# A change to a kernel

A Trainium2 kernel in raw Bass. Each change is traced through the code before it is run; then its result is given, and at the end why.

## The inputs

From the reference program:

~~~python
D_MODEL = 1024
BATCH = 1
SEQ = 512
DEPTH = 1
ATTN_HEAD_DIM = 64
ATTN_WIDTH = D_MODEL // 2
ATTN_HEADS = ATTN_WIDTH // ATTN_HEAD_DIM
GLA_HEADS = 4
GLA_VAL_WIDTH = D_MODEL // 2
GLA_KEY_WIDTH = GLA_VAL_WIDTH // 2
GLA_DK = GLA_KEY_WIDTH // GLA_HEADS
GLA_DV = GLA_VAL_WIDTH // GLA_HEADS
GLA_GATE_RANK = 16
GLA_TAU = 16.0
GLA_CHUNK = 64
MIX_WIDTH = ATTN_WIDTH + GLA_VAL_WIDTH
IN_SPLITS = (ATTN_WIDTH, ATTN_WIDTH, ATTN_WIDTH,
             GLA_KEY_WIDTH, GLA_KEY_WIDTH, GLA_VAL_WIDTH, GLA_VAL_WIDTH, 2 * GLA_GATE_RANK)
IN_WIDTH = sum(IN_SPLITS)
DILATED_BRANCHES = ((128, 1), (512, 4), (2048, 16))
HALF_SPAN = 64
T5_BUCKETS = 32
T5_MAX_DISTANCE = 1024
NEG_INF = -1e30
N_EXPERTS = 32
TOP_K = 4
D_FF = D_MODEL
SWIGLU_LIMIT = 7.0
SWIGLU_ALPHA = 1.702
MOE_BLOCK = 128
NORM_EPS = 1e-5
kernel_name = "hybrid_dilated_attn_gla_moe_encoder"
_drawn_inputs = setup_inputs
def setup_inputs(seed: int = 0) -> dict:
    key = jax.random.key(seed)
    ks = jax.random.split(key, 20)
    f32 = jnp.float32
    nrm = lambda k, shape, s: jax.random.normal(k, shape, f32) * s
    return {
        "x": nrm(ks[0], (BATCH, SEQ, D_MODEL), 1.0),
        "norm1_g": 1.0 + nrm(ks[1], (DEPTH, D_MODEL), 0.02),
        "w_in": nrm(ks[2], (DEPTH, D_MODEL, IN_WIDTH), D_MODEL ** -0.5),
        "rel_bias": nrm(ks[3], (T5_BUCKETS, ATTN_HEADS), 0.5),
        "gla_wg_fwd": nrm(ks[4], (DEPTH, GLA_GATE_RANK, GLA_KEY_WIDTH), GLA_GATE_RANK ** -0.5),
        "gla_bg_fwd": nrm(ks[5], (DEPTH, GLA_KEY_WIDTH), 0.1),
        "gla_wg_bwd": nrm(ks[6], (DEPTH, GLA_GATE_RANK, GLA_KEY_WIDTH), GLA_GATE_RANK ** -0.5),
        "gla_bg_bwd": nrm(ks[7], (DEPTH, GLA_KEY_WIDTH), 0.1),
        "gla_norm_g": 1.0 + nrm(ks[8], (DEPTH, GLA_VAL_WIDTH), 0.02),
        "w_out": nrm(ks[9], (DEPTH, MIX_WIDTH, D_MODEL), MIX_WIDTH ** -0.5),
        "norm2_g": 1.0 + nrm(ks[10], (DEPTH, D_MODEL), 0.02),
        "router_w": nrm(ks[11], (DEPTH, D_MODEL, N_EXPERTS), D_MODEL ** -0.5),
        "router_b": nrm(ks[12], (DEPTH, N_EXPERTS), 0.01),
        "moe_w1": nrm(ks[13], (DEPTH, N_EXPERTS, D_MODEL, 2 * D_FF), D_MODEL ** -0.5),
        "moe_b1": nrm(ks[14], (DEPTH, N_EXPERTS, 2 * D_FF), 0.01),
        "moe_w2": nrm(ks[15], (DEPTH, N_EXPERTS, D_FF, D_MODEL), D_FF ** -0.5),
        "moe_b2": nrm(ks[16], (DEPTH, N_EXPERTS, D_MODEL), 0.01),
        "final_g": 1.0 + nrm(ks[17], (D_MODEL,), 0.02),
    }
def setup_inputs(seed=0):
    import zlib
    import numpy as np
    out = dict(_drawn_inputs(seed))
    spreads = {}
    factors = {'moe_b1': 8.0, 'moe_b2': 8.0, 'final_g': 2.874}
    for name, (base, spread) in spreads.items():
        noise = np.random.default_rng([zlib.crc32(name.encode()), seed]).standard_normal(out[name].shape)
        drawn = base * np.exp(spread * noise) if base else spread * noise
        out[name] = __import__('jax').numpy.asarray(drawn.astype(out[name].dtype))
    for name, factor in factors.items():
        out[name] = (out[name] * factor).astype(out[name].dtype)
    return out
~~~

## The kernel

This version passes the check below. Parts that the changes do not touch are left out, as marked.

~~~python
from contextlib import ExitStack
import numpy as np
import concourse.bass as bass
from concourse import mybir
F32 = mybir.dt.float32
I32 = mybir.dt.int32
U32 = mybir.dt.uint32
ALU = mybir.AluOpType
ACT = mybir.ActivationFunctionType
AX = mybir.AxisListType
P = 128
D, SEQ = 1024, 512
NT, NK = SEQ // P, D // P
HA, DH = 8, 64
NP = HA // 2
HG, DK, DV = 4, 64, 128
CH = 64
NCH = SEQ // CH
RANK, TAU = 16, 16.0
IN_W = 3104
OFF_AQ, OFF_AK, OFF_AV, OFF_GQK, OFF_GV, OFF_GO, OFF_GZ = 0, 512, 1024, 1536, 2048, 2560, 3072
EPS = 1e-5
E, TOPK, FF = 32, 4, 1024
NF = FF // P
LIMIT, ALPHA = 7.0, 1.702
SLOTS = 96
MAXB = E + SEQ * TOPK // SLOTS
COLS = MAXB + 2
GR = 32
NG = SLOTS // GR
NJ = P // GR
THR = (SEQ - 1) // SLOTS
PAD = 4096
NEG = -1e30
REL = 1024
TW = SEQ + 3 * P
CI, CU, CO, CIO, CTH = 0, 128, 256, 384, 480
NCF = CTH + THR
CSEL = 0
CTK = CSEL + NG * P
CJ = CTK + NT * TOPK
NCL = CJ + 1
V1, V2, VB, VG, NV = 0, 8, 16, 20, 24
def shape_constants():
    cf, cl = np.zeros((P, NCF), np.float32), np.zeros((P, NCL), np.float32)
    cf[:, CI:CI + P] = np.eye(P)
    cf[:, CU:CU + P] = np.triu(np.ones((P, P)), 1)
    cf[:, CO:CO + P] = 1.0
    cf[:, CIO:CTH] = np.arange(CTH - CIO)
    cf[:, CTH:CTH + THR] = SLOTS * np.arange(1, THR + 1)
    p = np.arange(P)
    for g in range(NG):
        cl[:, CSEL + g * P:CSEL + (g + 1) * P] = p[:, None] == GR * g + p[None, :] % GR
    cl[:, CTK:CTK + NT * TOPK] = np.repeat(P * np.arange(NT), TOPK)[None, :] + p[:, None] - PAD
    cl[:, CJ] = NJ * PAD + p // GR
    s, c = np.arange(P)[:, None], np.arange(P)[None, :]
    same = s // CH == c // CH
    ci = np.zeros((P, 2 * P), np.int32)
    ci[:, 0:P] = same & (s <= c)
    ci[:, P:2 * P] = same & (s >= c)
    rel = (SEQ - 1) - np.arange(REL)
    n = np.abs(rel)
    nb, exact = 16, 8
    large = exact + (np.log(np.maximum(n, 1).astype(np.float32) / exact)
                     / np.log(1024 / exact) * (nb - exact)).astype(np.int32)
    bucket = np.where(rel > 0, nb, 0) + np.where(n < exact, n, np.minimum(large, nb - 1))
    count = sum(((rel % d == 0) & (n <= 64 * d)).astype(np.int32) for d in (1, 4, 16))
    oh = np.zeros((33, REL), np.float32)
    oh[bucket, np.arange(REL)] = 1.0
    oh[32] = np.where(count > 0, np.log(np.maximum(count, 1).astype(np.float32)), NEG)
    return cf, cl, ci, oh
ATTENTION_ORDER = (("s", 2), ("pt", 0), ("pt", 1), ("gT", 0), ("pv", 0), ("s", 3), ("pt", 2), ("pv", 1),
                   ("pv", 2), ("pt", 3), ("pv", 3))
def pre_jobs():
    jobs = [(("vec",), "v"), (("rel", 0), "v"), (("rel", 1), "a")]
    jobs += [(("nT", k), "va"[k % 2]) for k in range(NK)]
    jobs += [(("gqk", c), "a") for c in range(4)]
    jobs += [(("gz",), "v")] + [(("gate", i), "v") for i in range(4)]
    jobs += [(("gv", t), "a") for t in range(NT)] + [(("go", t), "a") for t in range(NT)]
    jobs += [(("aqk", c), "a") for c in range(8)] + [(("av", t), "a") for t in range(NT)]
    jobs += [(("s", hh, t), "v") for t in range(NT) for hh in range(2)]
    jobs += [(("kst", i), "a") for i in range(4)]
    jobs += [(("ds", i, par), "v") for i in range(4) for par in ((1, 0) if i < 2 else (0, 1))]
    jobs += [(("s", 2 + hh, t), "v") for t in range(NT) for hh in range(2)]
    for t in range(NT):
        jobs += [(("at", t, par), "v") for par in range(2)]
        if t:
            jobs += [(("o", t - 1, par), "a") for par in range(2)]
    jobs += [(("o", NT - 1, par), "a") for par in range(2)]
    for kind, i in ATTENTION_ORDER:
        if kind == "s":
            jobs += [(("s", 2 * i + hh, t), "v") for t in range(NT) for hh in range(2)]
        if kind == "pt":
            jobs += [(("pt", 2 * i + hh, kb), "vaaa"[kb]) for hh in range(2) for kb in range(NT)]
        if kind == "pv":
            jobs += [(("pv", i), "a")]
        if kind == "gT":
            jobs += [(("gT", h), "a") for h in range(HG)]
    for t in range(NT + 2):
        if t < NT:
            jobs += [(("wo", t, n), "v") for n in range(2)]
        if t >= 2:
            jobs += [(("lg", t - 2), "v")]
        if 1 <= t <= NT:
            jobs += [(("hT", t - 1, q), "va"[q]) for q in range(2)]
    jobs += [(("total",), "v"), (("rank",), "v"), (("tab",), "v"), (("gmT",), "a"), (("rep",), "v")]
    return jobs
def encoder_block(nc, x, norm1_g, norm2_g, bg_f, bg_b, gla_g, w_in, rel_bias, wg_f, wg_b, w_out, router_w, router_b,
                  w1, b1, w2, b2, final_g, const_f, const_late, const_i, const_rel, out):
    ctx = ExitStack()
    def sem(name):
        return ctx.enter_context(nc.semaphore(name))
    ARENA = 24832
    FIXED = 28376
    arena = ctx.enter_context(nc.sbuf_tensor("arena", [P, ARENA], F32))
    fixed = ctx.enter_context(nc.sbuf_tensor("fixed", [P, FIXED], F32))
    def view(buf, at, *shape, parts=P, dt=F32):
        n = int(np.prod(shape))
        a = buf[0:parts, at:at + n]
        if dt is not F32:
            a = a.bitcast(dt)
        if len(shape) == 2:
            a = a.rearrange("p (a b) -> p a b", a=shape[0])
        if len(shape) == 3:
            a = a.rearrange("p (a b c) -> p a b c", a=shape[0], b=shape[1])
        if len(shape) == 4:
            a = a.rearrange("p (a b c d) -> p a b c d", a=shape[0], b=shape[1], c=shape[2])
        return a
    R = [4096 * i for i in range(7)]
    win = {"gqk": view(arena, R[0], NK, 512), "gv": view(arena, R[1], NK, 512),
           "go": view(arena, R[2], NK, 512), "aq": view(arena, R[3], NK, 512),
           "ak": view(arena, R[4], NK, 512), "av": view(arena, R[5], NK, 512),
           "gz": view(arena, R[6], NK, 32)}
    gA, gT_ = view(arena, R[0], 4, 512), view(arena, R[0] + 2048, 4, 512)
    gB, QD = view(arena, R[1], 4, 512), view(arena, R[1] + 2048, 4, 512)
    KD, KS = view(arena, R[2], 4, 512), view(arena, R[2] + 2048, 4, 512)
    ST = view(arena, R[0], 4, NCH, DV)
    KN = view(arena, R[1], 4, NT, P)
    AB = view(arena, R[3], 4, 512)
    OS = view(arena, R[3] + 2048, NT, 512)
    WO = view(arena, R[4], NK, D)
    W1 = view(arena, 0, NK, 2 * FF)
    W2 = view(arena, R[4], NF, D)
    at = 0
    def take(n):
        nonlocal at
        at += n
        return at - n
    o_x, o_nt, o_qk, o_av = take(4096), take(4096), take(4096), take(2048)
    o_gqk, o_gv, o_go, o_zt = take(2048), take(2048), take(2048), take(512)
    o_t, o_a = take(4 * TW), take(2048)
    X = view(fixed, o_x, NT, D)
    NTt = view(fixed, o_nt, NK, SEQ)
    MIX = view(fixed, o_nt, NK, SEQ)
    XN = view(fixed, o_qk, NT, D)
    QK = view(fixed, o_qk, NK, SEQ)
    AV = view(fixed, o_av, NT, 512)
    SG = view(fixed, o_av, NT, 512)
    GQ, GK = view(fixed, o_gqk, 2, SEQ), view(fixed, o_gqk + 1024, 2, SEQ)
    GV, GO = view(fixed, o_gv, NT, 512), view(fixed, o_go, NT, 512)
    ZT = view(fixed, o_zt, SEQ, parts=32)
    LP = [view(buf, o, NT, SEQ) for buf, o in (
        (fixed, o_gqk), (fixed, o_nt), (arena, R[4]), (arena, R[4] + 2048),
        (fixed, o_gv), (arena, R[5]), (fixed, o_gqk), (fixed, o_a))]
    PT = [view(arena, R[1] + 2048 * i, NT, SEQ) for i in range(4)]
    RELF = view(fixed, o_go, REL, parts=HA)
    OH = view(fixed, o_gv, REL, parts=33)
    TB = view(fixed, o_t, 4, TW)
    MSQ = view(fixed, o_a, 3, 512)
    HN = view(fixed, o_qk, NT, D)
    HT = view(fixed, o_gqk, 2, NK, P)
    OHT = view(fixed, o_gqk + 3584, NT, TOPK, E)
    OHV = view(fixed, o_nt + 512, NT, TOPK, E)
    MSEL = view(fixed, o_gqk + 4096, NT, E)
    RK = view(fixed, o_nt + 1152, NT, E)
    LG = view(fixed, o_gqk + 4224, NT, E)
    MX = view(fixed, o_gqk + 4352, NT, 8)
    IX = view(fixed, o_gqk + 4384, NT, 8, dt=U32)
    IXF = view(fixed, o_gqk + 4416, NT, 8)
    GT = view(fixed, o_nt + 1504, NT, TOPK)
    RA, SA, OV, CA = (view(fixed, o_nt + 1520 + 16 * i, NT * TOPK) for i in range(4))
    OVC = view(fixed, o_nt + 1584, NT * TOPK, THR)
    CMP = view(fixed, o_nt + 1664, E, THR)
    NB = view(fixed, o_nt + 1824, E)
    BE = view(fixed, o_nt + 1856, E)
    BS = view(fixed, o_nt + 1888, E)
    EF = view(fixed, o_nt + 1920, MAXB, parts=1)
    g4 = view(fixed, o_nt + 1984, NT, 1)
    EC = view(fixed, o_nt + 2048, MAXB, E, parts=1)
    GM = view(fixed, o_nt + 3800, NT, E)
    ONS = view(fixed, o_gqk + 2048, NT * TOPK, SLOTS)
    ONC = view(fixed, o_av, 2, NT * TOPK, COLS)
    T96 = view(fixed, o_av + 1760, 2, COLS, parts=SLOTS)
    XG = view(fixed, o_qk, D, parts=SLOTS)
    XT = view(fixed, o_qk + 1024, NK, SLOTS)
    HB = view(fixed, o_nt, NG, 2 * FF // NJ)
    SGM = view(fixed, o_nt + 1536, NG, FF // NJ)
    ACTV = view(fixed, o_nt + 2304, NG, FF // NJ)
    ATT = view(fixed, o_gqk, NG, 2, NJ, GR)
    YN = view(fixed, o_gqk + 768, NG, D // NJ)
    o_l = o_t + 2304
    CL = view(fixed, o_l, NCL)
    SID = view(fixed, o_l + NCL, NG, COLS, dt=I32)
    GAT = view(fixed, o_l + NCL + NG * COLS, NG, COLS)
    TOK = view(fixed, o_l + NCL + 2 * NG * COLS, COLS, parts=SLOTS, dt=I32)
    B1T = view(fixed, o_t, 2 * FF // NJ)
    B1Q = view(fixed, o_t + 512, 2 * FF // NJ)
    FG = view(fixed, o_a, D)
    CF = view(fixed, take(NCF), NCF)
    CIt = view(fixed, take(2 * P), 2 * P, dt=I32)
    VT = view(fixed, take(NV), NV)
    GI = view(fixed, take(1), 1, parts=SLOTS, dt=I32)
    SI = view(fixed, take(NG), NG, dt=I32)
    GTC = view(fixed, take(NG), NG)
    GMT = view(fixed, o_a + 1024, SEQ, parts=E)
    B2R = view(fixed, o_t + 1024, D, parts=E)
    EG = view(fixed, take(32), 4, NCH)
    st4 = view(fixed, take(NT), NT)
    st16 = view(fixed, take(16), NT, HG)
    mx4 = view(fixed, take(16), 4, NT)
    den4 = view(fixed, take(16), 4, NT)
    rden = view(fixed, take(16), 4, NT)
    EMAP = view(fixed, take(64), 64, parts=1, dt=I32)
    RB = view(fixed, take(E), E)
    held = view(fixed, take(3 + NG), 3 + NG)
    RWs = view(fixed, o_t + 2048, NK, E)
    assert at <= FIXED, at
    VRW = view(fixed, o_zt, P, parts=NV)
    RX = view(fixed, o_zt + 128, HA, parts=33)
    WGt = view(fixed, o_t + 3 * FF, 2, 256, parts=32)
    JUNK = view(fixed, o_a, D)
    ident = CF[:, CI:CI + P]
    ones = CF[:, CO:CO + P]
    above = CF[:, CU:CU + P]
    bank = [ctx.enter_context(nc.psum_tensor(f"bank{i}", [P, 512], F32)) for i in range(8)]
    rel_d = nc.dram_tensor("rel_d", [HA, REL], F32)
    hn_d = nc.dram_tensor("hn_d", [SEQ, D], F32)
    sum_d = nc.dram_tensor("sum_d", [SEQ * NJ, D // NJ], F32)
    jobs = pre_jobs()
    index = {name: j for j, (name, _) in enumerate(jobs)}
    emptied = []
    count = {"v": 0, "a": 0}
    for _, e in jobs:
        count[e] += 1
        emptied.append(count[e])
    bank_full = sem("bank_full")
    bank_empty = {"v": sem("bank_empty_v"), "a": sem("bank_empty_a")}
    def bank_of(name):
        return bank[index[name] % 8]
    def wait_empty(eng, *names):
        most = {}
        for n in names:
            j = index[n]
            most[jobs[j][1]] = max(most.get(jobs[j][1], 0), emptied[j])
        for e, v in most.items():
            eng.wait_ge(bank_empty[e], v)
    def wait_full(eng, name):
        eng.wait_ge(bank_full, index[name] + 1)
    s_const, s_vec, s_oh, s_rel, s_wg = (sem(n) for n in (
        "const_loaded", "vec_loaded", "onehot_loaded", "relbias_loaded", "gatew_loaded"))
    s_x = [sem(f"x{t}_loaded") for t in range(NT)]
    s_win = {k: sem(f"win_{k}_loaded") for k in ("gqk", "gz", "gv", "go", "aq", "ak", "av")}
    s_relst, s_wo, s_rw = sem("rel_stored"), sem("wout_loaded"), sem("router_loaded")
    s_tb = [sem(f"toeplitz{i}_loaded") for i in range(4)]
    s_ms = sem("pool_memset")
    ch_v, ch_a = sem("vector_chain"), sem("scalar_chain")
    s_sq, s_sd, s_xn = sem("squares_summed"), sem("root_taken"), sem("x_normalized")
    s_var = sem("variance_ready")
    s_ln = sem("gate_log_ready")
    s_b, s_gd, s_ex, s_k = sem("decay_sum_ready"), sem("decay_rest_ready"), sem("decay_exp_ready"), sem("decayed_ready")
    s_sge, s_sgd = sem("gate_exp_ready"), sem("silu_ready")
    s_zero = sem("score_buffer_zero")
# ... lines 273 to 296 left out
    PE_PER_BLOCK = NK + NF // 2
    LATE = 3
    STEPS = 9
# ... lines 300 to 302 left out
    def _(sp):
# ... lines 304 to 310 left out
        for name, off, w in (("gqk", OFF_GQK, 512), ("gz", OFF_GZ, 32), ("gv", OFF_GV, 512),
                             ("go", OFF_GO, 512), ("aq", OFF_AQ, 512), ("ak", OFF_AK, 512),
                             ("av", OFF_AV, 512)):
            sp.dma_start(win[name], wv[:, :, off:off + w]).then_inc(s_win[name], 16)
        wait_empty(sp, *[("gT", h) for h in range(HG)])
        def first_w1(slots):
            for k in slots:
                sp.dma_start(W1[:, k, :], w1[0, k * P:(k + 1) * P, :]).then_inc(s_w1[k], 16)
        first_w1((0, 1, 6, 7))
        wait_full(sp, ("pt", 5, NT - 1))
        sp.dma_start(WO, w_out.rearrange("(k p) n -> p k n", p=P)).then_inc(s_wo, 16)
        wait_full(sp, ("pv", NP - 1))
        first_w1((2, 3, 4, 5))
        wait_empty(sp, ("s", HA - 1, NT - 1))
# ... lines 325 to 359 left out
    def _(pe):
        done = [0]
        def begin(name):
            j = index[name]
            assert j == done[0], (name, jobs[done[0]])
            done[0] += 1
            if j >= 8:
                pe.wait_ge(bank_empty[jobs[j - 8][1]], emptied[j - 8])
            return bank[j % 8]
        def full(ins):
            ins.then_inc(bank_full, 1)
# ... lines 371 to 387 left out
        def features(name, w, c):
            b = begin(name)
            for k in range(NK):
                m = pe.matmul(b[:, :], w[:, k, c * P:(c + 1) * P], NTt[:, k, :], start=k == 0, stop=k == NK - 1)
            full(m)
        def tokens(name, w, t):
            b = begin(name)
            for k in range(NK):
                m = pe.matmul(b[:, :], NTt[:, k, t * P:(t + 1) * P], w[:, k, :], start=k == 0, stop=k == NK - 1)
            full(m)
# ... lines 398 to 421 left out
        def attention_scores(i):
            for t in range(NT):
                for hh in range(2):
                    r = slice(DH * hh, DH * hh + DH)
                    b = begin(("s", 2 * i + hh, t))
                    full(pe.matmul(b[:, :], QK[r, i, t * P:(t + 1) * P], QK[r, NP + i, :], start=True, stop=True))
# ... lines 428 to 449 left out
        def scores(t):
            for par in range(2):
                b = begin(("at", t, par))
                r = slice(DK * par, DK * par + DK)
                for fc in range(2):
                    for d in range(2):
                        i = 2 * d + fc
                        n = 2 * fc + d
                        m = pe.matmul(b[:, n * P:(n + 1) * P], KD[r, i, t * P:(t + 1) * P],
                                      QD[r, i, t * P:(t + 1) * P], start=True, stop=True)
                full(m)
# ... lines 461 to 485 left out
        gla_out(NT - 1)
        for kind, i in ATTENTION_ORDER:
            if kind == "s":
                attention_scores(i)
            if kind == "gT":
                for h in range(HG):
                    b = begin(("gT", h))
                    for t in range(NT):
                        if h == 0:
                            pe.wait_ge(s_os, t + 1)
                        m = pe.transpose(b[:, t * P:(t + 1) * P], OS[:, t, h * DV:(h + 1) * DV], ident)
                    full(m)
            if kind == "pv":
                wait_empty(pe, *[("pt", 2 * i + hh, kb) for hh in range(2) for kb in range(NT)])
                b = begin(("pv", i))
                for kb in range(NT):
                    for hh in range(2):
# ... lines 503 to 505 left out
                full(m)
            if kind == "pt":
                for h in (2 * i, 2 * i + 1):
                    pe.wait_ge(s_pn, NT * h + NT)
                    for kb in range(NT):
                        b = begin(("pt", h, kb))
                        for t in range(NT):
                            m = pe.transpose(b[:, t * P:(t + 1) * P], LP[h][:, t, kb * P:(kb + 1) * P], ident)
                        full(m)
        wait_empty(pe, ("pv", NP - 1), *[("gT", h) for h in range(HG)])
        pe.wait_ge(s_wo, 16)
        for t in range(NT + 2):
# ... lines 518 to 570 left out
        def x_transposes(n):
            pe.wait_ge(s_gath, n)
            for q in range(2):
                for c in range(4):
                    k = 4 * q + c
                    m = pe.transpose(bank[6 + q][:, c * SLOTS:(c + 1) * SLOTS], XG[:, k * P:(k + 1) * P],
                                     ident[0:SLOTS, 0:SLOTS])
                m.then_inc(s_xtp, 1)
        def hidden(r, k):
            for j in range(NJ):
                m = pe.matmul(bank[r][GR * j:GR * (j + 1), :], XT[:, k, GR * r:GR * (r + 1)],
                              W1[:, k, 512 * j:512 * (j + 1)], start=k == 0, stop=k == NK - 1)
            return m
        def product(r, f2):
            for c in range(2):
                for j in range(NJ):
                    m = pe.matmul(bank[3 + r // 2][GR * j:GR * (j + 1), 256 * (r % 2):256 * (r % 2 + 1)],
                                  ATT[:, r, c, f2, :], W2[:, 2 * f2 + c, 256 * j:256 * (j + 1)],
                                  start=f2 == 0 and c == 0 and r != 1, stop=f2 == NF // 2 - 1 and c == 1,
                                  skip_group_check=True)
            return m
        wait_empty(pe, ("rep",), ("gmT",))
        x_transposes(16)
        blocks = pe.value_load(EMAP[0:1, MAXB:MAXB + 1], min_val=E, max_val=MAXB)
        with pe.Fori(0, blocks) as g:
            pe.wait_ge(s_xt, 2 * g + 2)
            for k in range(NK - LATE):
                pe.wait_ge(s_w1[k], 16 * g + 16)
                for r in range(NG):
                    m = hidden(r, k)
                m.then_inc(s_used, 1)
            for k in range(NK - LATE, NK):
                pe.wait_ge(s_w1[k], 16 * g + 16)
            for r in range(NG):
                for k in range(NK - LATE, NK):
                    m = hidden(r, k)
                    if r == NG - 1:
                        m.then_inc(s_used, 1)
                if r < NG - 1:
                    m.then_inc(s_hf, 1)
            def act_transposes(r):
                pe.wait_ge(s_act, NG * g + r + 1)
                for c in range(2):
                    m = pe.transpose(bank[r][:, c * P:(c + 1) * P], ACTV[:, r, c * P:(c + 1) * P], ident)
                m.then_inc(s_atp, 1)
            act_transposes(0)
            x_transposes(16 * g + 32)
            pe.wait_ge(s_at, NG * g + 1)
            for f2 in range(2):
                pe.wait_ge(s_w2[f2], 16 * g + 16)
                product(0, f2)
            act_transposes(1)
            pe.wait_ge(s_w2[2], 16 * g + 16)
            product(0, 2)
            pe.wait_ge(s_at, NG * g + 2)
            for f2 in range(3):
                product(1, f2)
            pe.wait_ge(s_w2[3], 16 * g + 16)
            product(0, 3)
            act_transposes(2)
            product(1, 3).then_inc(s_yf, 1)
            pe.wait_ge(s_at, NG * g + 3)
            for f2 in range(4):
                product(2, f2).then_inc(s_used, 1)
        nb = pe.value_load(EMAP[0:1, MAXB:MAXB + 1], min_val=E, max_val=MAXB)
        pe.wait_ge(s_yn, NG * nb)
        pe.wait_ge(s_xt, 2 * nb + 2)
        pe.wait_ge(s_b2, 16)
        for t in range(NT):
            for n in range(2):
                pe.matmul(bank[2 * t + n][:, :], GMT[:, t * P:(t + 1) * P], B2R[:, n * 512:(n + 1) * 512],
                          start=True, stop=True).then_inc(s_gb, 1)
    @block.gpsimd
    def _(pool):
        pool.memset(held, 0.0)
        pool.memset(RX, 1.0).then_inc(s_ms, 1)
        pool.memset(WGt, 0.0).then_inc(s_ms, 1)
        pool.wait_ge(s_ms, 2)
        pool.dma_start(RX[0:E, :], rel_bias).then_inc(s_rel, 16)
        pool.dma_start(WGt[0:RANK, 0, :], wg_f).then_inc(s_wg, 16)
        pool.dma_start(WGt[RANK:2 * RANK, 1, :], wg_b).then_inc(s_wg, 16)
        pool.wait_ge(s_sq, NT)
        pool.memset(MSQ[:, 0:2, :], 1.0).then_inc(s_ms, 1)
        pool.wait_ge(s_ms, 3)
        pool.memset(MSQ[:, 0, bass.ds(0, NCH, CH)], 0.0).then_inc(s_ms, 1)
        pool.memset(MSQ[:, 1, bass.ds(CH - 1, NCH, CH)], 0.0).then_inc(s_ms, 1)
        wait_full(pool, ("aqk", 3))
        pool.memset(AB, 0.0).then_inc(s_zero, 1)
        def hold(n):
            pool.tensor_tensor(held[:, 2 + n:3 + n], held[:, 0:1], held[:, 1:2], ALU.add)
        wait_empty(pool, ("s", HA - 1, NT - 1))
        pool.memset(B1Q, 0.0).then_inc(s_b1z, 1)
        last_token, last_row = (pool.to_reg(n - 1) for n in (SEQ, SEQ * NJ))
        pool.wait_ge(s_hst, 16)
        wait_full(pool, ("hT", NT - 1, 1))
        pool.memset(XG, 0.0).then_inc(s_idx, 1)
        pool.wait_ge(s_tabr, 1)
        def gather(column, copied):
            pool.tensor_copy(GI, TOK[:, column]).then_inc(s_idx, 1)
            pool.wait_ge(s_idx, copied)
            hold(NG)
            pool.indirect_dma_start(out=XG, out_offset=None, in_=hn_d.ap(),
                                    in_offset=bass.IndirectOffsetOnAxis(GI, 0),
                                    bounds_check=last_token, oob_is_err=False).then_inc(s_gath, 16)
        gather(slice(0, 1), 2)
        pool.wait_ge(s_xtp, 2)
        gather(slice(1, 2), 3)
        pool.wait_ge(s_tabr, 2)
        pool.wait_ge(s_acc0, 16)
        blocks = pool.value_load(EMAP[0:1, MAXB:MAXB + 1], min_val=E, max_val=MAXB)
        with pool.Fori(0, blocks) as g:
            pool.wait_ge(s_gath, 16 * g + 32)
            pool.wait_ge(s_xtp, 2 * g + 4)
            gather(bass.ds(g + 2, 1), 2 * g + 4)
            pool.tensor_copy(SI, SID[:, :, bass.ds(g, 1)].rearrange("p a b -> p (a b)")).then_inc(s_idx, 1)
            pool.wait_ge(s_idx, 2 * g + 5)
            for r in range(NG):
                pool.wait_ge(s_yn, NG * g + r + 1)
                hold(r)
                pool.indirect_dma_start(out=sum_d.ap(), out_offset=bass.IndirectOffsetOnAxis(SI[:, r:r + 1], 0),
                                        in_=YN[:, r, :], in_offset=None, bounds_check=last_row, oob_is_err=False,
                                        compute_op=ALU.add).then_inc(s_yst, 16)
            pool.wait_ge(s_yst, 48 * g + 48)
    @block.scalar
    def _(act):
        chain = [0]
        def link(ins):
            chain[0] += 1
            ins.then_inc(ch_a, 1)
            act.wait_ge(ch_a, chain[0])
        def emptied_by(ins):
            ins.then_inc(bank_empty["a"], 1)
        def plain(name, dst, scale=1.0):
            wait_full(act, name)
            emptied_by(act.activation(dst, bank_of(name)[:, :], ACT.Copy, scale=scale))
        act.dma_start(CIt, const_i).then_inc(s_const, 16)
        act.dma_start(OH, const_rel).then_inc(s_oh, 16)
        for t in range(NT):
            act.wait_ge(s_x[t], 16)
            if t:
                act.wait_ge(s_sq, t)
            act.activation(JUNK, X[:, t, :], ACT.Square, accum_out=st4[:, t:t + 1]).then_inc(s_sq, 1)
        act.wait_ge(s_var, 1)
        act.activation(st4, st4, ACT.Sqrt).then_inc(s_sd, 1)
        wait_full(act, ("rel", 1))
        emptied_by(act.activation(RELF[:, 512:1024], bank_of(("rel", 1))[0:HA, :], ACT.Copy))
        wait_empty(act, ("rel", 0), ("rel", 1))
        act.dma_start(rel_d.ap(), RELF).then_inc(s_relst, 16)
        wait_empty(act, ("vec",))
        for k in range(1, NK, 2):
            plain(("nT", k), NTt[:, k, :], VT[:, V1 + k:V1 + k + 1])
        for c in range(4):
            plain(("gqk", c), (GQ if c < 2 else GK)[:, c % 2, :], 0.125 if c < 2 else 1.0)
        for i in range(4):
            wait_empty(act, ("gate", i))
            link(act.activation(gT_[:, i, :], gA[:, i, :], ACT.Abs))
            link(act.activation(gT_[:, i, :], gT_[:, i, :], ACT.Exp, scale=-1.0))
            act.activation(gT_[:, i, :], gT_[:, i, :], ACT.Ln, bias=1.0).then_inc(s_ln, 1)
        wait_full(act, ("rel", 1))
        act.wait_ge(s_relst, 16)
        wait_full(act, ("gate", 3))
        for h in range(4):
            act.dma_start(TB[:, h, :], bass.AP(rel_d, h * REL, [[1, P], [1, TW]])).then_inc(s_tb[h], 16)
        for t in range(NT):
            plain(("gv", t), GV[:, t, :])
        for t in range(NT):
            plain(("go", t), GO[:, t, :])
        wait_empty(act, ("go", NT - 1))
        for t in range(NT):
            act.activation(SG[:, t, :], GO[:, t, :], ACT.Exp, scale=-1.0).then_inc(s_sge, 1)
        for i in range(4):
            act.wait_ge(s_b, i + 1)
            act.wait_ge(s_gd, i + 1)
            first = 0 if i >= 2 else CH - 1
            act.activation(EG[:, i, :], gB[:, i, bass.ds(first, NCH, CH)], ACT.Exp, scale=1.0 / TAU).then_inc(s_ex, 1)
            act.activation(QD[:, i, :], gB[:, i, :], ACT.Exp, scale=1.0 / TAU).then_inc(s_ex, 1)
            act.activation(KD[:, i, :], gB[:, i, :], ACT.Exp, scale=-1.0 / TAU).then_inc(s_ex, 1)
            act.activation(KS[:, i, :], KS[:, i, :], ACT.Exp, scale=1.0 / TAU).then_inc(s_ex, 1)
        for c in range(8):
            plain(("aqk", c), QK[:, c, :], 0.125 if c < 4 else 1.0)
        act.wait_ge(s_sgd, NT)
        for t in range(NT):
            plain(("av", t), AV[:, t, :])
        for i in range(4):
            wait_full(act, ("kst", i))
            emptied_by(act.activation(KN[:, i, :, :], bank_of(("kst", i))[:, :].rearrange("p (a b) -> p a b", b=P), ACT.Copy))
        def probs(h):
            act.wait_ge(s_neg, h // 2 + 1)
            for t in range(NT):
                act.activation(LP[h][:, t, :], LP[h][:, t, :], ACT.Exp, bias=mx4[:, h % 4, t:t + 1],
                               accum_out=den4[:, h % 4, t:t + 1]).then_inc(s_p, 1)
            if h < 4:
                act.dma_start(TB[:, h, :], bass.AP(rel_d, (h + 4) * REL, [[1, P], [1, TW]])
                              ).then_inc(s_tb[h], 16)
        probs(0)
        probs(1)
        for t in range(NT):
            for par in range(2):
                wait_full(act, ("o", t, par))
                emptied_by(act.activation(OS[:, t, :].rearrange("p (f q e) -> p q f e", f=2, q=2)[:, par, :, :],
                                          bank_of(("o", t, par))[:, 0:256].rearrange("p (f e) -> p f e", f=2), ACT.Copy))
            if t < 2:
                probs(2 + t)
        def transposed_probs(*heads):
            for h in heads:
                for kb in range(1, NT):
                    plain(("pt", h, kb), PT[h % 4][:, kb, :])
        def attention_out(i):
            plain(("pv", i), MIX[:, i, :])
        probs(4)
        transposed_probs(0, 1)
        probs(5)
        transposed_probs(2, 3)
        act.wait_ge(s_var, 2)
        act.activation(st16, st16, ACT.Sqrt).then_inc(s_sd, 1)
        for h in range(HG):
            plain(("gT", h), MIX[:, 4 + h, :], VT[:, VG + h:VG + h + 1])
        attention_out(0)
        probs(6)
        transposed_probs(4, 5)
        probs(7)
        attention_out(1)
        attention_out(2)
        transposed_probs(6, 7)
        attention_out(3)
        wait_full(act, ("s", HA - 1, NT - 1))
        act.wait_ge(s_neg, NP)
        act.dma_start(RWs, router_w.rearrange("(k p) e -> p k e", p=P)).then_inc(s_rw, 16)
        act.dma_start(CL, const_late).then_inc(s_rw, 16)
        act.dma_start(RB, bass.AP(router_b.tensor, 0, [[0, P], [1, E]])).then_inc(s_rw, 16)
        def transposed(t):
            wait_full(act, ("hT", t, 1))
            emptied_by(act.activation(HT[:, t % 2, 4:8, :],
                                      bank_of(("hT", t, 1))[:, :].rearrange("p (a b) -> p a b", b=P), ACT.Copy))
        wait_full(act, ("pt", HA - 1, NT - 1))
        for t in range(NT):
            wait_empty(act, ("wo", t, 1))
            act.activation(JUNK, X[:, t, :], ACT.Square, accum_out=st4[:, t:t + 1]).then_inc(s_sq, 1)
            act.wait_ge(s_var, 3 + t)
            act.activation(st4[:, t:t + 1], st4[:, t:t + 1], ACT.Sqrt).then_inc(s_sd, 1)
            if t:
                transposed(t - 1)
        transposed(NT - 1)
        act.wait_ge(s_xn, 2 * NT)
        act.dma_start(hn_d.ap().rearrange("(t p) d -> p t d", p=P), HN).then_inc(s_hst, 16)
        act.dma_start(sum_d.ap().rearrange("(t p j) n -> p t (j n)", p=P, j=NJ), X).then_inc(s_acc0, 16)
        act.wait_ge(s_exg, 1)
        act.activation(GT, GT, ACT.Exp).then_inc(s_exr, 1)
        wait_full(act, ("gmT",))
        emptied_by(act.activation(GMT, bank_of(("gmT",))[0:E, :], ACT.Copy))
        act.dma_start(FG, bass.AP(final_g.tensor, 0, [[0, P], [1, D]])).then_inc(s_fg, 16)
        act.wait_ge(s_emap, 1)
        blocks = act.value_load(EMAP[0:1, MAXB:MAXB + 1], min_val=E, max_val=MAXB)
        with act.Fori(0, blocks) as g:
            def sigmoid(r):
                act.wait_ge(s_gi, NG * g + r + 1)
                act.activation(SGM[:, r, :], HB[:, r, 0:512:2], ACT.Sigmoid, scale=ALPHA).then_inc(s_sig, 1)
            def transposed_act(r):
                act.wait_ge(s_atp, NG * g + r + 1)
                act.activation(ATT[:, r, :, :, :].rearrange("p c j t -> p (c j t)"),
                               bank[r][:, 0:256], ACT.Copy).then_inc(s_at, 1)
            sigmoid(0)
            sigmoid(1)
            transposed_act(0)
            sigmoid(2)
            transposed_act(1)
            transposed_act(2)
            act.wait_ge(s_idx, 2 * g + 4)
            act.wait_ge(s_gc, g + 1)
            for r in range(NG):
                if r < 2:
                    act.wait_ge(s_yf, g + 1)
                else:
                    act.wait_ge(s_used, PE_PER_BLOCK * g + PE_PER_BLOCK)
                act.activation(YN[:, r, :], bank[3 + r // 2][:, 256 * (r % 2):256 * (r % 2 + 1)], ACT.Copy,
                               scale=GTC[:, r:r + 1]).then_inc(s_yn, 1)
        for t in range(NT):
            act.wait_ge(s_acc, t + 1)
            act.activation(HB[:, 0:2, :].rearrange("p a b -> p (a b)"), X[:, t, :], ACT.Square,
                           accum_out=st4[:, t:t + 1]).then_inc(s_sq, 1)
            act.wait_ge(s_var, 7 + t)
            act.activation(st4[:, t:t + 1], st4[:, t:t + 1], ACT.Sqrt).then_inc(s_sd, 1)
    @block.vector
    def _(v):
        chain = [0]
        def link(ins):
            chain[0] += 1
            ins.then_inc(ch_v, 1)
            v.wait_ge(ch_v, chain[0])
        def emptied_by(ins):
            ins.then_inc(bank_empty["v"], 1)
        def chunks(a):
            return a.rearrange("p (n c) -> p n c", c=CH)
        def bcast(a, n):
            return a.unsqueeze(len(a.shape)).to_broadcast([*a.shape, n])
        def inv_root(stat, n, nth, k):
            v.tensor_scalar(stat, stat, 1.0 / k, EPS, ALU.mult, ALU.add).then_inc(s_var, 1)
            v.wait_ge(s_sd, nth)
            link(v.reciprocal(stat, stat))
        v.wait_ge(s_const, 32)
        wait_full(v, ("vec",))
        emptied_by(v.tensor_copy(VT, bank_of(("vec",))[:, 0:NV]))
        wait_full(v, ("rel", 0))
        emptied_by(v.tensor_copy(RELF[:, 0:512], bank_of(("rel", 0))[0:HA, :]))
        v.wait_ge(s_sq, NT)
        inv_root(st4, NT, 1, D)
        for t in range(NT):
            v.tensor_scalar(XN[:, t, :], X[:, t, :], st4[:, t:t + 1], None, ALU.mult).then_inc(s_xn, 1)
        wait_empty(v, ("vec",))
        for k in range(0, NK, 2):
            wait_full(v, ("nT", k))
            emptied_by(v.tensor_scalar(NTt[:, k, :], bank_of(("nT", k))[:, :], VT[:, V1 + k:V1 + k + 1], None, ALU.mult))
        wait_full(v, ("gz",))
        emptied_by(v.tensor_copy(ZT, bank_of(("gz",))[0:32, :]))
        for i in range(4):
            wait_full(v, ("gate", i))
            emptied_by(v.tensor_scalar(gA[:, i, :], bank_of(("gate", i))[:, :], VT[:, VB + i:VB + i + 1], None,
                                       ALU.add))
        v.wait_ge(s_ms, 5)
        wait_full(v, ("go", NT - 1))
        for i in range(4):
            v.wait_ge(s_ln, i + 1)
            link(v.scalar_tensor_tensor(gA[:, i, :], gA[:, i, :], 0.0, gT_[:, i, :], ALU.min, ALU.subtract))
            rev = slice(None, None, -1 if i >= 2 else 1)
            v.tensor_tensor_scan(gB[:, i, rev], MSQ[:, i // 2, rev], gA[:, i, rev], 0.0,
                                 ALU.mult, ALU.add).then_inc(s_b, 1)
            v.wait_ge(s_b, i + 1)
            first = 0 if i >= 2 else CH - 1
            v.tensor_tensor(chunks(KS[:, i, :]), bcast(gB[:, i, bass.ds(first, NCH, CH)], CH), chunks(gB[:, i, :]),
                            ALU.subtract).then_inc(s_gd, 1)
        for t in range(NT):
            v.wait_ge(s_sge, t + 1)
            link(v.tensor_scalar(SG[:, t, :], SG[:, t, :], 1.0, None, ALU.add))
            link(v.reciprocal(SG[:, t, :], SG[:, t, :]))
            v.tensor_tensor(GO[:, t, :], GO[:, t, :], SG[:, t, :], ALU.mult).then_inc(s_sgd, 1)
        wait_empty(v, ("gqk", 3))
        for i in range(4):
            v.wait_ge(s_ex, 4 * i + 4)
            v.tensor_tensor(KS[:, i, :], KS[:, i, :], GK[:, i % 2, :], ALU.mult).then_inc(s_k, 1)
            v.tensor_tensor(KD[:, i, :], KD[:, i, :], GK[:, i % 2, :], ALU.mult).then_inc(ch_v, 1)
            v.tensor_tensor(QD[:, i, :], QD[:, i, :], GQ[:, i % 2, :], ALU.mult).then_inc(ch_v, 1)
            chain[0] += 2
        v.wait_ge(ch_v, chain[0])
        def logits(i):
            pair = slice(2 * (i % 2), 2 * (i % 2) + 2)
            for t in range(NT):
                for h in (2 * i, 2 * i + 1):
                    if t == 0:
                        v.wait_ge(s_tb[h % 4], 16 * (h // 4 + 1))
                    wait_full(v, ("s", h, t))
                    emptied_by(v.tensor_tensor_reduce(
                        out=LP[h][:, t, :], in0=bank_of(("s", h, t))[:, :],
                        in1=TB[:, h % 4, t * P:t * P + SEQ][:, ::-1], scale=1.0, scalar=-3.0e38,
                        op0=ALU.add, op1=ALU.max, accum_out=mx4[:, h % 4, t:t + 1]))
            wait_empty(v, ("s", 2 * i + 1, NT - 1))
            v.tensor_scalar(mx4[:, pair, :], mx4[:, pair, :], -1.0, None, ALU.mult).then_inc(s_neg, 1)
        def normalize(i):
            for h in (2 * i, 2 * i + 1):
                v.wait_ge(s_p, NT * (h + 1))
                v.reciprocal(rden[:, h % 4, :], den4[:, h % 4, :]).then_inc(s_rd, 1)
                v.wait_ge(s_rd, h + 1)
                for t in range(NT):
                    v.tensor_scalar(LP[h][:, t, :], LP[h][:, t, :], rden[:, h % 4, t:t + 1], None,
                                    ALU.mult).then_inc(s_pn, 1)
        def transposed_probs(*heads):
            for h in heads:
                wait_full(v, ("pt", h, 0))
                emptied_by(v.tensor_copy(PT[h % 4][:, 0, :], bank_of(("pt", h, 0))[:, :]))
        def gla_squares(t):
            wait_empty(v, ("o", t, 1))
            link(v.tensor_tensor(MSQ[:, 2, :], OS[:, t, :], OS[:, t, :], ALU.mult))
            link(v.tensor_reduce(st16[:, t, :], MSQ[:, 2, :].rearrange("p (h e) -> p h e", h=HG), AX.X, ALU.add))
        logits(0)
        for i in range(4):
            back = i >= 2
            wait_full(v, ("ds", i, 1 if back else 0))
            v.wait_ge(s_ex, 4 * i + 4)
            order = range(NCH - 1, 0, -1) if back else range(NCH - 1)
            for q, n in enumerate(order):
                add = bank_of(("ds", i, n % 2))[:, (n // 2) * DV:(n // 2 + 1) * DV]
                to = n - 1 if back else n + 1
                if q == 0:
                    ins = v.tensor_copy(ST[:, i, to, :], add)
                else:
                    ins = v.scalar_tensor_tensor(ST[:, i, to, :], ST[:, i, n, :], EG[:, i, n:n + 1], add,
                                                 ALU.mult, ALU.add)
                if q < NCH - 3:
                    link(ins)
                else:
                    emptied_by(ins)
                    wait_empty(v, ("ds", i, n % 2))
        logits(1)
        mask = CIt[:, 0:2 * P].rearrange("p (d c) -> p d c", d=2)
        v.wait_ge(s_zero, 1)
        for t in range(NT):
            for par in range(2):
                wait_full(v, ("at", t, par))
                if t >= 2:
                    wait_full(v, ("o", t - 2, 1))
                for fc in range(2):
                    ins = v.copy_predicated(
                        AB[:, 2 * (t % 2) + par, fc * 256:(fc + 1) * 256].rearrange("p (d c) -> p d c", d=2), mask,
                        bank_of(("at", t, par))[:, fc * 256:(fc + 1) * 256].rearrange("p (d c) -> p d c", d=2))
                    if fc == 0:
                        link(ins)
                emptied_by(ins)
            if t == 1:
                normalize(0)
            if t >= 2:
                gla_squares(t - 2)
        logits(2)
        normalize(1)
        transposed_probs(0, 1)
        gla_squares(NT - 2)
        gla_squares(NT - 1)
        inv_root(st16, 16, 2, DV)
        for t in range(NT):
            o3 = OS[:, t, :].rearrange("p (h e) -> p h e", h=HG)
# ... lines 989 to 1001 left out
        def top4(t):
            wait_full(v, ("lg", t))
            emptied_by(v.tensor_tensor(LG[:, t, :], bank_of(("lg", t))[:, 0:E], RB, ALU.add))
            wait_empty(v, ("lg", t))
            link(v.max(MX[:, t, :], LG[:, t, :]))
            link(v.max_index(IX[:, t, :], MX[:, t, :], LG[:, t, :]))
            link(v.tensor_copy(IXF[:, t, :], IX[:, t, :]))
            link(v.tensor_tensor(OHT[:, t, :, :], bcast(IXF[:, t, 0:TOPK], E),
                                 io.unsqueeze(1).to_broadcast([P, TOPK, E]), ALU.is_equal))
            v.tensor_reduce(MSEL[:, t, :], OHT[:, t, :, :].rearrange("p k e -> p e k"), AX.X, ALU.add).then_inc(s_dt, 1)
# ... lines 1012 to 1040 left out
        def chosen(dst, by_expert):
            link(v.tensor_tensor(OHV, OHT, by_expert, ALU.mult))
            link(v.tensor_reduce(dst.rearrange("p (t k) -> p t k", t=NT), OHV, AX.X, ALU.add))
# ... lines 1044 to 1079 left out
        def gain(q):
            return bcast(VT[:, V2 + 4 * q:V2 + 4 * q + 4], SLOTS)
        def four(b):
            return b[:, 0:4 * SLOTS].rearrange("p (a b) -> p a b", a=4)
        def next_tokens(base, n):
            v.wait_ge(s_b1, n)
            for q in range(2):
                v.wait_ge(s_xtp, base + q + 1)
                v.tensor_tensor(XT[:, 4 * q:4 * q + 4, :], four(bank[6 + q]), gain(q), ALU.mult).then_inc(s_xt, 1)
            v.stream_shuffle(B1T, B1Q, [0] * GR).then_inc(s_b1p, 1)
# ... lines 1090 to 1092 left out
        before = chain[0]
        with v.Fori(0, blocks) as g:
            steps = [0]
            def step(ins):
                steps[0] += 1
                ins.then_inc(ch_v, 1)
                v.wait_ge(ch_v, STEPS * g + before + steps[0])
            v.wait_ge(s_xt, 2 * g + 2)
            v.wait_ge(s_b1p, g + 1)
            def clamp(r):
                if r < NG - 1:
                    v.wait_ge(s_hf, 2 * g + r + 1)
                else:
                    v.wait_ge(s_used, PE_PER_BLOCK * g + NK)
                z = HB[:, r, :]
                glu, lin = z[:, 0:512:2], z[:, 1:512:2]
                step(v.tensor_tensor(z, bank[r][:, :], B1T, ALU.add))
                v.tensor_scalar(glu, glu, LIMIT, None, ALU.min).then_inc(s_gi, 1)
                step(v.tensor_scalar(lin, lin, LIMIT, -LIMIT, ALU.min, ALU.max))
                v.wait_ge(s_gi, NG * g + r + 1)
                step(v.scalar_tensor_tensor(lin, lin, 1.0, glu, ALU.add, ALU.mult))
            def swiglu(r):
                v.wait_ge(s_sig, NG * g + r + 1)
                v.tensor_tensor(ACTV[:, r, :], HB[:, r, 1:512:2], SGM[:, r, :], ALU.mult).then_inc(s_act, 1)
# ... lines 1117 to 1124 left out
        def final_step(ins):
            sums[0] += 1
            ins.then_inc(s_sum, 1)
            v.wait_ge(s_sum, sums[0])
        def add_rows(t):
            v.wait_ge(s_yl[t], 16)
            for n in range(2):
                half = X[:, t, 512 * n:512 * (n + 1)]
                v.wait_ge(s_gb, 2 * t + n + 1)
                ins = v.tensor_tensor(half, bank[2 * t + n][:, :], half, ALU.add)
            ins.then_inc(s_acc, 1)
        def final_norm(t):
            v.wait_ge(s_sq, 2 * NT + t + 1)
            st = st4[:, t:t + 1]
            v.tensor_scalar(st, st, 1.0 / D, EPS, ALU.mult, ALU.add).then_inc(s_var, 1)
            v.wait_ge(s_sd, 7 + t)
            final_step(v.reciprocal(st, st))
            v.scalar_tensor_tensor(X[:, t, :], X[:, t, :], st, FG, ALU.mult, ALU.mult).then_inc(s_fin, 1)
# ... lines 1143 to 1149 left out
def kernel(**inputs):
# ... lines 1151 to 1165 left out
    args = [nc.dram_tensor(f"in_{n}", v.shape, mybir.dt.from_np(v.dtype), kind="ExternalInput").ap()
            for n, v in arrays.items()]
    args.append(nc.dram_tensor("out_y", (SEQ, D), F32, kind="ExternalOutput").ap())
# ... lines 1169 to 1172 left out
~~~

## The check

Each version is built for the chip and then run in the instruction-level simulator with its race detector on. The run must end, and the outputs must be finite and agree with the reference within bounds. A version can fail by a data race, a semaphore race, a deadlock, NaN or inf, wrong values, a read of memory that it has not written, or a refusal by the build. The simulator fills memory that was never written with NaN and refuses most reads of bytes that still belong to an earlier tile.

## Change 1, to the kernel above

~~~diff
--- before.py
+++ after.py
@@ -69,7 +69,7 @@
     oh[bucket, np.arange(REL)] = 1.0
     oh[32] = np.where(count > 0, np.log(np.maximum(count, 1).astype(np.float32)), NEG)
     return cf, cl, ci, oh
-ATTENTION_ORDER = (("s", 2), ("pt", 0), ("pt", 1), ("gT", 0), ("pv", 0), ("s", 3), ("pt", 2), ("pv", 1),
+ATTENTION_ORDER = (("s", 2), ("pt", 0), ("pt", 1), ("pv", 0), ("s", 3), ("gT", 0), ("pt", 2), ("pv", 1),
                    ("pv", 2), ("pt", 3), ("pv", 3))
 def pre_jobs():
     jobs = [(("vec",), "v"), (("rel", 0), "v"), (("rel", 1), "a")]
@@ -781,11 +781,11 @@
         transposed_probs(0, 1)
         probs(5)
         transposed_probs(2, 3)
+        attention_out(0)
         act.wait_ge(s_var, 2)
         act.activation(st16, st16, ACT.Sqrt).then_inc(s_sd, 1)
         for h in range(HG):
             plain(("gT", h), MIX[:, 4 + h, :], VT[:, VG + h:VG + h + 1])
-        attention_out(0)
         probs(6)
         transposed_probs(4, 5)
         probs(7)
~~~

### Trace

1. Hunk 1 moves `("gT", 0)` in `ATTENTION_ORDER` from before `("pv", 0)` to after `("s", 3)`. This renumbers jobs, and so changes banks (`index % 8`), `emptied` counts and PE issue order. Hunk 2 moves ACT's `attention_out(0)` ahead of `act.wait_ge(s_var, 2)`, the `st16` Sqrt (which increments `s_sd`) and the four gT copies.

2. Job indices by hand: vec and rel 0-2, nT 3-10, gqk 11-14, gz 15, gate 16-19, gv 20-23, go 24-27, aqk 28-35, av 36-39, s 40-47, kst 48-51, ds 52-59, s 60-67, at/o 68-83. Then s of heads 4,5 is 84-91, pt of heads 0,1 is 92-99 and pt of heads 2,3 is 100-107. The old order had gT at 108-111 and pv0 at 112. The new one has pv0 at 108, s of heads 6,7 at 109-116, gT at 117-120 and pt of heads 4,5 at 121-128.

3. Does each evacuating engine still release in job order? ACT: pt 0..3, pv0, gT, pt 4,5, pv1, pv2, matching the new list after hunk 2. The relative order of "v" jobs (s 4,5; pt(0..3,0); s 6,7) is unchanged by moving "a" jobs. The counts stay consistent.

4. What must PE have before pv0? `begin` does `pe.wait_ge(bank_empty[jobs[j - 8][1]], emptied[j - 8])`. With j = 108, j - 8 = 100, which is ("pt", 2, 0). Its engine is `"vaaa"[0]` = "v". Previously pv0 at 112 looked at 104, ("pt", 3, 0), also "v", while gT at 108 looked at 100.

5. The value awaited, counting "v" jobs: vec 1, rel0 2, four nT 6, gz 7, gates 11, s 19, ds 27, s 35, at 43, s of heads 4,5 51, pt(0,0) 52, pt(1,0) 53, pt(2,0) 54. So PE waits for `bank_empty_v` >= 54 at pv0.

6. Where does the vector engine reach 54? The printed order after the `at` loop is `logits(2)` (to 51), `normalize(1)`, `transposed_probs(0, 1)` (52, 53), `gla_squares(NT - 2)`, `gla_squares(NT - 1)`, `inv_root(st16, 16, 2, DV)`. None of the printed lines before `inv_root` copies pt(2,0). Its release must come after that call, in this stream (lines 989 to 1001 are left out). An unseen line there cannot run before `inv_root` finishes.

7. What does `inv_root` need? It increments `s_var` to 2, then runs `v.wait_ge(s_sd, nth)` with nth = 2. Increment 1 of `s_sd` was ACT's Sqrt of `st4` for x. Increment 2 is `act.activation(st16, st16, ACT.Sqrt).then_inc(s_sd, 1)`. The remaining Sqrts sit later on ACT.

8. Can ACT reach that Sqrt? Its order is now `probs(5)`, `transposed_probs(2, 3)`, `attention_out(0)`, then the Sqrt. `probs(5)` needs `s_neg` >= 3, given by `logits(2)`. `transposed_probs(2, 3)` copies jobs 101-103 and 105-107. PE issues 100-107 once jobs 92-99 are emptied (ACT's `transposed_probs(0, 1)` and V's 52, 53) and `s_pn` reaches 16 from `normalize(1)`. All of that is supplied, so ACT arrives at `attention_out(0)`, whose `plain` runs `wait_full(act, ("pv", 0))`, that is `bank_full` >= 109.

9. `bank_full` stands at 108 after job 107. Only pv0's `full(m)` makes 109, behind the wait for 54 in step 5. The ring is: PE waits for V to empty pt(2,0); V waits in `inv_root` for `s_sd` = 2; ACT owes that Sqrt but waits for pv0 from PE.

10. Could another increment break the ring? `bank_empty_v` is incremented only by V's `emptied_by`, and V is stopped at 53. The chained semaphore waits belong to in-order streams; the Trainium skill, "PSUM — Partial Sum Buffer", calls the ScalarE and VectorE queues strict FIFO. Gpsimd at this point touches neither `s_sd` nor these counts. In the old order ACT ran the Sqrt before any wait on gT or pv0, so V went on.

11. Remaining places: pv0's `wait_empty(pe, ...)` for heads 0 and 1 is met by 53 and ACT's copies, so it adds nothing. gT at 117 would read `OS` after `s_os`, and MIX halves 4-7 are disjoint from MIX 0; neither is reached. SP's `wait_empty` on gT is satisfied later than before, likewise not reached.

12. The forecast is a stop certain on every schedule: PE, ACT and V hold one another at pv0, with V one release short (53 of 54). No earlier race appears on the traced path. The outcome expected is deadlock.

Verdict before the run: it deadlocks (chance of passing: 2 in 100).

### Result

The version deadlocked.

~~~text
DeadlockException: Deadlock detected!
simulate(): machine quiescent with 66 timeline(s) still parked — deadlock:
  core 0 I-1613: parked on SemWait { wait: SyncWait { sync_type: semaphore, id: 101, ant_name: Some("bank_empty_v"), wait_mode: sem_ge_imm, wait_value: Some(63), wait_reg: None }, receive_overhead_ns: 35 }
  core 0 I-1924: parked on SemWait { wait: SyncWait { sync_type: semaphore, id: 100, ant_name: Some("bank_full"), wait_mode: sem_ge_imm, wait_value: Some(109), wait_reg: None }, receive_overhead_ns: 8 }
[cut]
~~~

## Trying a fix

Step 9 found this ring. `bank_full` 109 is ACT's wait in `attention_out(0)`; `bank_empty_v` 63 is Pool's downstream wait for `("s", HA - 1, NT - 1)`, not PE's 54, which the cut hides. The `st16` Sqrt must precede `attention_out(0)`; the new job order can stay.

~~~diff
--- before.py
+++ after.py
@@ -782,7 +782,7 @@
         probs(5)
         transposed_probs(2, 3)
-        attention_out(0)
         act.wait_ge(s_var, 2)
         act.activation(st16, st16, ACT.Sqrt).then_inc(s_sd, 1)
+        attention_out(0)
         for h in range(HG):
             plain(("gT", h), MIX[:, 4 + h, :], VT[:, VG + h:VG + h + 1])
~~~

The Sqrt needs only V's second `s_var`, so V leaves `inv_root` and can release pt(2,0), giving PE its 54. ACT still empties pv0 before gT, as the job list requires. Job 116 needs pv0's bank, and gT at 117 to 120 needs releases 56 to 59 from `logits(3)`; neither needs gT first. The left-out vector lines are the remaining risk, since a wait there could tie gT to scores of heads 6 and 7, but that looks unlikely. Chance of passing: 91 in 100.

The patched version passed the check.

The run confirms that moving the Sqrt ahead of `attention_out(0)` opens the ring; the patched version was not run on a chip. This is a cure that keeps the new job order, and gives up only copying pv0 before the `s_var` wait. By the printed lines, the `s_var` wait and the Sqrt could also stand ahead of `transposed_probs(2, 3)`. "63 is Pool's downstream wait" is only likely, since the message names no engine. That `logits(3)` gives releases 56 to 59 rests on left-out lines.

## Why change 1 failed

The rule comes from the code: in one engine's stream, no wait may stand before an increment on which it depends, through however many engines. Before the change PE also waited at job 108, then gT, for the bank of `("pt", 2, 0)`; ACT took the Sqrt before it waited for gT or pv0, so Vector could go on.

A chip would hang too (not run): the three streams hold the same waits, and the Trainium skill's "Debugging Trainium Hangs" lists unsatisfiable waits as a cause.

The trace in hindsight. The forecast of a deadlock was right, and steps 5 to 9 decided it. Step 10 is false in "Gpsimd at this point touches neither `s_sd` nor these counts": Pool waits on `bank_empty_v`, though it increments neither. Step 11 is likely false in calling SP's gT wait "likewise not reached": on the printed lines only DMA starts precede it, so SP likely parks there, but part of SP's stream is left out. Neither affects the ring. Step 6 rested on left-out lines for where pt(2,0) is copied; the order of the printed lines already put that after `inv_root`, and both the deadlock and the pass of the patched version agree.

To carry over. When a job in a rotating bank list or its copy on the evacuating engine is moved, follow every wait that must pass before the job is filled, here the one for the job eight places back, to the engine that releases it. Then check that no increment this engine needs, directly or through other engines, stands behind the copy in the evacuating engine's stream.
